# A change to a kernel

A Trainium2 kernel in Tile. Each change is traced through the code before it is run; then its result is given, and at the end why.

## The inputs

From the reference program:

~~~python
D_MODEL = 1024
BATCH = 1
SEQ = 512
DEPTH = 2
N_A_LAYERS = DEPTH // 2
N_B_LAYERS = DEPTH - N_A_LAYERS
SSM_GROUP = 16
SSM_GROUPS = D_MODEL // SSM_GROUP
SSM_STATE = 64
SSM_CHUNK = 128
DT_MIN = 1e-3
DT_MAX = 1e-1
HEAD_DIM = 64
N_HEADS = D_MODEL // HEAD_DIM
N_KV_HEADS = N_HEADS // 4
GQA_GROUP = N_HEADS // N_KV_HEADS
WINDOW = 128
ATTN_BLOCK = 128
ROPE_THETA = 500000.0
ROT_DIM = HEAD_DIM // 4
D_FF = 4 * D_MODEL
PLE_DIM = 256
RMS_EPS = 1e-6
NEG_INF = -1e30
RET_HEADS = 8
RET_DK = 64
RET_DV = 128
RET_CHUNK = 128
CONV_W = 1024
CONV_K = 3
MLA_HEADS = 8
MLA_NOPE = 128
MLA_ROPE = 64
MLA_DV = 128
Q_LORA = 384
KV_LORA = 256
ROPE_BASE = 10000.0
EPS = 1e-6
N_EVEN = (DEPTH + 1) // 2
N_ODD = DEPTH // 2
RET_QK = RET_HEADS * RET_DK
RET_V = RET_HEADS * RET_DV
EVEN_SPLITS = (RET_QK, RET_QK, RET_V, RET_V, CONV_W, CONV_W, CONV_W, CONV_W)
EVEN_IN = sum(EVEN_SPLITS)
EVEN_MIX = RET_V + CONV_W
MLA_QK = MLA_NOPE + MLA_ROPE
MLA_V = MLA_HEADS * MLA_DV
def setup_inputs(seed=0):
    out = dict(first_inputs(seed))
    for name, value in second_inputs(seed + 1).items():
        if name != "x":
            out[name + "_2"] = value
    return out
def setup_inputs(seed=0):
    import zlib
    import numpy as np
    out = dict(_drawn_inputs(seed))
    spreads = {}
    factors = {'norm_mix': 3.442,
     'ssm_lambda_re': 8.0,
     'kv_norm': 5.161,
     'attn_sinks': 3.323,
     'norm_ple': 8.0,
     'post_norm_2': 2.852,
     'even_conv_b_2': 8.0,
     'ret_gn_2': 5.016,
     'q_a_norm_2': 8.0,
     'kv_a_norm_2': 4.708}
    for name, (base, spread) in spreads.items():
        noise = np.random.default_rng([zlib.crc32(name.encode()), seed]).standard_normal(out[name].shape)
        drawn = base * np.exp(spread * noise) if base else spread * noise
        out[name] = __import__('jax').numpy.asarray(drawn.astype(out[name].dtype))
    for name, factor in factors.items():
        out[name] = (out[name] * factor).astype(out[name].dtype)
    return out
~~~

## The kernel

This version passes the check below. Parts that the changes do not touch are left out, as marked.

~~~python
import math
from contextlib import ExitStack
import numpy as np
import concourse.bass as bass
import concourse.tile as tile
from concourse import mybir
F32 = mybir.dt.float32
F32R = mybir.dt.float32r
I32 = mybir.dt.int32
AF = mybir.ActivationFunctionType
ALU = mybir.AluOpType
AX = mybir.AxisListType
PSUM = bass.MemoryType.PSUM
DRAM = bass.MemoryType.DRAM
P = 128
S = 512
D = 1024
EPS = 1e-6
NT = D // P
# ... lines 20 to 24 left out
def _weight_chunks(a):
    out = []
    def k8(w, m, k0=0):
        out.append(_tiles(w, [(k, m) for k in range(k0, k0 + 8)]))
    def wo_half(w, k0, mps):
        for mp in mps:
            out.append(_tiles(w, [(k0 + k, mp * 2 + m) for m in range(2) for k in range(4)]))
# ... lines 32 to 57 left out
    for kh in range(2):
# ... lines 59 to 71 left out
        for kp in range(4):
# ... lines 73 to 87 left out
    for m in range(14):
        k8(oin, m)
    qb = a["w_qb_2"][0].reshape(384, 8, 192)
    qb = np.concatenate([qb[:, :, 128:].reshape(384, 512), qb[:, :, :128].reshape(384, 1024)], axis=1)
    kvb = a["w_kvb_2"][0].reshape(256, 8, 256)
    kn = np.ascontiguousarray(kvb[:, :, :128]).reshape(256, 1024)
    vv = np.ascontiguousarray(kvb[:, :, 128:]).reshape(256, 1024)
    for ch in range(2):
        out.append(np.concatenate([vv[k * P:(k + 1) * P, ch * 512:(ch + 1) * 512] for k in range(2)], axis=1))
    for m in range(2):
        out.append(_tiles(qb, [(k, m * 2 + j) for j in range(2) for k in range(3)]))
# ... lines 99 to 108 stand in the diff
_COLS = {n: 8 * i for i, n in enumerate(_GAINS)}
_COLS["sinks"] = 8 * len(_GAINS)
_COLS["inv"] = _COLS["sinks"] + 16
_COLS["sgn"] = _COLS["inv"] + 1
# ... lines 113 to 115 left out
def _consts(a):
    c = np.zeros((P, _NCST), np.float32)
    def put(n, v):
        v = np.asarray(v, np.float32).reshape(-1, P).T
# ... lines 120 to 135 left out
    half = np.arange(P) % 32
# ... lines 137 to 142 left out
def _shape_consts():
    idn = np.eye(P, dtype=np.float32)
# ... lines 145 to 149 left out
    prev = np.where(k > q, 0.0, -1e30).astype(np.float32)
    kc0 = np.concatenate([idn, bones, dmask], axis=1)
    inv = (np.float32(500000.0) ** (-(np.arange(0, 16, 2, dtype=np.float32)) / np.float32(16))).astype(np.float32)
    ang = (np.arange(S, dtype=np.float32)[:, None] * inv[None, :]).astype(np.float32).astype(np.float64)
    cosT = np.ones((P, S), np.float32)
    sinT = np.zeros((P, S), np.float32)
# ... lines 156 to 160 left out
    kc1 = np.concatenate([prev, caus, cosT, sinT], axis=1)
    kc2 = caus
    lg = np.log1p(-np.exp2(-5.0 - np.arange(8)))
    rel = np.arange(S)[None, :] - r[:, None]
    dec = np.where(rel >= 0, np.exp(lg[:, None, None] * np.maximum(rel, 0)) * 0.125, 0.0).astype(np.float32)
    return kc0, kc1, kc2, dec
def pack(a):
    a = {k: np.asarray(v) for k, v in a.items()}
    ch = _weight_chunks(a)
    wts = np.zeros((len(ch), P, 1024), np.float32)
# ... lines 171 to 175 left out
    xs = xc[:, ::-1].transpose(1, 4, 3, 2, 0).reshape(P, 4096)
    xt = x.reshape(64, 8, 8, P).transpose(3, 2, 1, 0).reshape(P, 8, S)
    p0 = a["p"][0, 0].reshape(64, 8, 2, P).transpose(3, 2, 1, 0).reshape(P, 2 * S)
    p1 = a["p"][1, 0].T.reshape(2, P, S).transpose(1, 0, 2).reshape(P, 2 * S)
    pT = np.concatenate([p0, p1], axis=1)
    def gn(v):
        return v.reshape(2, 32, 64).transpose(0, 2, 1).reshape(P, 32)
    lre, lim = gn(a["ssm_lambda_re"][0]), gn(a["ssm_lambda_im"][0])
    ldt = gn(np.broadcast_to(a["ssm_log_dt"][0][:, None], (64, 64)))
    def gnh(v):
        return v.reshape(2, 32, 64, 16).transpose(0, 2, 1, 3).reshape(P, 512)
    br, bi = gnh(a["ssm_b_re"][0]), gnh(a["ssm_b_im"][0])
    cr, ci = (gnh(a[k][0].transpose(0, 2, 1)) for k in ("ssm_c_re", "ssm_c_im"))
    g0 = gnh(np.broadcast_to(a["norm_mix"][0].reshape(64, 1, 16), (64, 64, 16)))
# ... lines 190 to 196 stand in the diff
        self.tc, self.nc, self.io, self.widths = tc, tc.nc, io, widths
        self.es = es
        self.n = 0
        self.wraw = self.pool("wraw", 3)
        self.wh = self.pool("wh", 4)
        self.wl = self.pool("wl", 4)
        self.cp = self.pool("cp", 1)
        self.sqp = self.pool("sqp", 2)
        self.wi_dma = 0
        self.wi_split = 0
        self.wi = 0
        self.raw, self.HL = {}, {}
        self.pend, self.late, self.hold = [], [], False
        self.low, self.look = self.nc.vector, 2
    def pool(self, name, bufs, space=None, es=None, side=None):
        kw = {} if space is None else {"space": space}
        if side is not None:
            kw["side"] = side
        return (es or self.es).enter_context(self.tc.tile_pool(name=name, bufs=bufs, **kw))
    def nm(self, s="t"):
        self.n += 1
        return f"{s}_{self.n}"
    def T(self, pool, shape, tag, dt=F32, **kw):
        return pool.tile(shape, dt, tag=tag, name=self.nm(tag), **kw)
# ... lines 221 to 228 left out
    def _split_high(self):
# ... lines 230 to 235 left out
        self.nc.scalar.activation(H[:, :w], t[:, :w], AF.Copy)
        self.HL[i] = (H, L)
        self.wi_split += 1
        return lambda: self.low.tensor_tensor(L[:, :w], t[:, :w], H.bitcast(F32)[:, :w], ALU.subtract)
    def _split_to(self, j):
        while self.wi_split <= min(j, len(self.widths) - 1):
            self._split_high()()
# ... lines 243 to 257 stand in the diff
    def defer(self, fn):
        self.pend.append(fn)
    def flush(self):
        if self.hold:
            return
        todo, self.late, self.pend = self.late + self.pend, [], []
        for fn in todo:
            nxt = fn()
            if nxt is not None:
                self.late.append(nxt)
    def finish(self):
        self._split_to(self.wi + 2)
        while self.pend or self.late:
            self.flush()
    def g(self, name, m):
        c = _COLS[name] + m
        return self.cst[:, c:c + 1]
    def split(self, src, pool, tag, gain=None, n=S):
        nc = self.nc
        H = self.T(pool, [P, n], tag + "h", F32R)
        L = self.T(pool, [P, n], tag + "l", F32R)
        if gain is None:
            nc.scalar.activation(H, src, AF.Copy)
            nc.vector.tensor_tensor(L, src, H.bitcast(F32), ALU.subtract)
        else:
            nc.scalar.activation(H, src, AF.Copy, scale=gain)
            nc.vector.scalar_tensor_tensor(L, src, gain, H.bitcast(F32), ALU.mult, ALU.subtract)
        return H, L
    def split2(self, src, pool, tag, gain=None):
        H = self.T(pool, [P, S], tag + "h", F32R)
        L = self.T(pool, [P, S], tag + "l", F32R)
        if gain is None:
            self.nc.scalar.activation(H, src, AF.Copy)
        else:
            self.nc.scalar.activation(H, src, AF.Copy, scale=gain)
        def low():
            if gain is None:
                self.nc.vector.tensor_tensor(L, src, H.bitcast(F32), ALU.subtract)
            else:
                self.nc.vector.scalar_tensor_tensor(L, src, gain, H.bitcast(F32), ALU.mult, ALU.subtract)
        return (H, L), low
    def mm3(self, ps, W, ti, x, first, last):
        H, L = W
        mm = self.nc.tensor.matmul
        wh, wl = H[:, ti * P:(ti + 1) * P], L[:, ti * P:(ti + 1) * P]
        mm(ps, wh, x[0], start=first, stop=False)
        mm(ps, wh, x[1], start=False, stop=False)
        mm(ps, wl, x[0], start=False, stop=last)
    def mm3r(self, ps, x, blk, W, c0, n, first, last):
        H, L = W
        mm = self.nc.tensor.matmul
        xh, xl = x[0][:, blk * P:(blk + 1) * P], x[1][:, blk * P:(blk + 1) * P]
        mm(ps, xh, H[:, c0:c0 + n], start=first, stop=False)
        mm(ps, xh, L[:, c0:c0 + n], start=False, stop=False)
        mm(ps, xl, H[:, c0:c0 + n], start=False, stop=last)
    def newton(self, pool, x, tag, n):
        v = self.nc.vector
        y = self.T(pool, [P, n], tag + "y")
        t = self.T(pool, [P, n], tag + "t")
        v.tensor_scalar(y.bitcast(I32), x.bitcast(I32), -0.5, 1597463007.0, ALU.mult, ALU.add)
        for _ in range(3):
            v.tensor_tensor(t, y, y, ALU.mult)
# ... lines 320 to 326 stand in the diff
            nc.scalar.activation(ss, src, AF.Square, **kw)
# ... lines 328 to 338 stand in the diff
        self.ps = k.T(self.psum, [P, S], self.tag)
# ... lines 340 to 347 stand in the diff
        self.tok = k.newton(k.sm, ms, "nr", 4)
        rs = [self.tok]
        if self.ss2 is not None:
            t = k.T(k.sm, [P, 4], "nt2")
            v.tensor_tensor(t, self.tok, self.tok, ALU.mult)
            v.tensor_tensor(t, t, self.ps[:, 4:8], ALU.mult)
            ms2 = k.T(k.sm, [P, 4], "nms2")
            v.tensor_scalar(ms2, t, 1.0 / self.d, EPS, ALU.mult, ALU.add)
            r2 = k.newton(k.sm, ms2, "nr2", 4)
            self.tok2 = k.T(k.sm, [P, 4], "ntok2")
# ... lines 358 to 360 left out
        for r in rs:
            dg = k.T(k.sm, [P, S], "dg", bufs=2)
            v.tensor_tensor(dg.rearrange("p (b c) -> p b c", b=4), k.idn.unsqueeze(1).broadcast_to([P, 4, P]),
                            r.unsqueeze(2).broadcast_to([P, 4, P]), ALU.mult)
            self.dgs.append(dg)
    def stage2(self):
        k, nc = self.k, self.k.nc
        out = []
        for i, dg in enumerate(self.dgs):
            ps = self.ps if i == 0 else k.T(self.psum, [P, S], self.tag)
            nc.tensor.matmul(ps, k.onesm, dg, start=True, stop=True)
            B = k.T(k.sm, [P, S], "r1B" if len(self.dgs) > 1 and i == 0 else "rB", bufs=1 if len(self.dgs) > 1 and i == 0 else 3)
            nc.scalar.activation(B, ps, AF.Copy)
            out.append(B)
# ... lines 375 to 399 stand in the diff
            hook(ms[-1])
def _pp(k, l, psum, pool, xpool, scr):
    nc = k.nc
    pt = k.T(pool, [P, 2, S], "pt", bufs=1)
    nc.sync.dma_start(pt, k.io["pT"].rearrange("p (l j s) -> p l j s", l=2, j=2)[:, l])
# ... lines 405 to 412 left out
    lows = [k._split_high() for _ in range(2)]
# ... lines 414 to 419 left out
    for mq in range(2):
        W = k.wnext(1024)
# ... lines 422 to 429 left out
def _s5(k, open_y, ppd, kpd):
    nc, io = k.nc, k.io
    v, pl, ac, te = nc.vector, nc.gpsimd, nc.scalar, nc.tensor
    with ExitStack() as es:
# ... lines 434 to 448 left out
        with es1:
# ... lines 450 to 501 left out
            Z = k.T(so, [P, 2, 32, 65], "Z")
# ... lines 503 to 787 left out
        for mp in range(4):
# ... lines 789 to 805 left out
def _ple(k, l, xs, norm, psum, fin, es, ppd):
# ... lines 807 to 813 left out
    def ev(m, ps):
# ... lines 815 to 817 left out
        def rest():
            nc.vector.tensor_tensor(z, z, pps[m], ALU.mult)
            if l == 0:
                hn = k.T(k.hp, [P, S], "h", bufs=9)
                nc.vector.tensor_tensor(hn.rearrange("p (c t) -> p t c", t=8),
                                        k.h[m].rearrange("p (t c) -> p t c", t=8),
                                        z.rearrange("p (t c) -> p t c", t=8), ALU.add)
                k.h[m] = hn
            else:
                nc.vector.tensor_tensor(k.h[m], k.h[m], z, ALU.add)
            return fin(m)
        return rest
    for m in range(4):
# ... lines 831 to 844 stand in the diff
def _swa(k, xk, ss, fin, es):
    nc, io = k.nc, k.io
    v, pl, ac, te = nc.vector, nc.gpsimd, nc.scalar, nc.tensor
    pool = k.pool("swa", 1, es=es)
    kc = k.T(pool, [P, 2 * P + 2 * S], "kc1")
    nc.scalar.dma_start(kc, io["kc1"])
    mk = k.T(pool, [P, 2 * P], "mk", F32R)
    v.tensor_copy(mk, kc[:, 0:2 * P])
    cosT, sinT = kc[:, 2 * P:2 * P + S], kc[:, 2 * P + S:]
    sc = 0.125
    c_s = _COLS["sinks"]
    with ExitStack() as es1:
        pm = k.pool("swp", 3, PSUM, es=es1)
        norm = _Norm(k, ss, D, pm, "mm")
        kraw = []
        Ws = [k.wnext(1024) for _ in range(2)]
        for m in range(2):
            kraw.append(k.T(pm, [P, S], "mm", bufs=3))
# ... lines 863 to 875 stand in the diff
            for b in range(4):
                for kk in range(4):
                    k.mm3r(vps[b], xk[kh * 4 + kk], b, W, kk * 256, 256, kh == 0 and kk == 0, kh == 1 and kk == 3)
            if kh == 0:
                norm.stage2()
# ... lines 881 to 888 stand in the diff
            ac.activation(V[:, b], vps[b], AF.Copy, scale=norm.tok[:, b:b + 1])
        kd = [k.T(pool, [P, S], f"kd{g}") for g in range(4)]
        for g in range(4):
            src = kt[g // 2][64 * (g % 2):64 * (g % 2) + 64]
            for hf in range(2):
# ... lines 894 to 913 stand in the diff
            dst = [pA[:, 0:128], pA[:, 128:384], pB[:, 0:256], pB[:, 256:512]]
            for b in range(4):
                k0 = max(b - 1, 0) * P
                te.matmul(dst[b], q[lo:lo + 64, b * P:(b + 1) * P], kk[lo:lo + 64, k0:(b + 1) * P],
                          start=True, stop=False)
# ... lines 919 to 925 stand in the diff
            v.tensor_reduce(mx[:, 1:2], pA[:, 128:384], AX.X, ALU.max)
            v.tensor_reduce(mx[:, 2:4], pB.rearrange("p (b c) -> p b c", b=2), AX.X, ALU.max)
            nm = k.T(pool, [P, 4], "nmx", bufs=2)
# ... lines 929 to 934 stand in the diff
                ac.activation(pt[:, cols[b][0]:cols[b][1]], dst[b], AF.Exp, bias=nm[:, b:b + 1], scale=sc,
                              accum_out=dn[:, b:b + 1])
            ek = k.T(pool, [P, 4], "ek", bufs=2)
            ac.activation(ek, nm, AF.Exp, bias=sk)
            def norm_p():
                v.tensor_tensor(dn, dn, ek, ALU.add)
                v.reciprocal(dn, dn)
                for b in range(4):
                    w = pt[:, cols[b][0]:cols[b][1]]
                    v.tensor_scalar(w, w, dn[:, b:b + 1], None, ALU.mult)
            return pt, norm_p
        def transp(pt):
            tA = k.T(pm, [P, S], "tp", bufs=3)
# ... lines 948 to 953 stand in the diff
            return sT
        ops = {}
        def pv(hh, sT):
            j, r = hh // 2, hh % 2
            if r == 0:
                ops[j] = k.T(pm, [P, S], "tp", bufs=3)
            ps = ops[j]
            g = hh // 4
            for b in range(4):
                o = ps[64 * r:64 * r + 64, b * P:(b + 1) * P]
                if b > 0:
# ... lines 965 to 974 stand in the diff
                    k.mm3(pss[mi], W, mi * 4 + kk, os_[k0 + kk], kk == 0, kk == 3)
            def ev(mp=mp, pss=pss):
                rests = []
                for mi in range(2):
                    m = mp * 2 + mi
                    v.tensor_tensor(k.h[m], k.h[m], pss[mi], ALU.add)
                    if k0:
                        rests.append(fin(m))
                if k0:
                    return lambda: [f() for f in rests] and None
            if k0:
                k.defer(ev)
            else:
                ev()
# ... lines 989 to 1015 stand in the diff
def _tables(k, pool):
    nc, io = k.nc, k.io
    v = nc.vector
    pi = k.T(k.sqp, [P, S], "sq").bitcast(I32)
    nc.scalar.dma_start(pi, io["pos"])
    cosT = k.T(pool, [P, S], "cosT")
    sinT = k.T(pool, [P, S], "sinT")
    v.tensor_copy(sinT, pi)
    v.tensor_scalar(sinT, sinT, k.g("inv", 0), None, ALU.mult)
    kk = k.T(k.sqp, [P, S], "sq")
    _reduce(nc, cosT, sinT, kk)
    nc.scalar.activation(sinT, cosT, AF.Sin)
    nc.scalar.activation(cosT, cosT, AF.Sin, scale=0.5)
# ... lines 1029 to 1032 left out
def _even(k, xs, norm, cosT, sinT, psum, es, ys, ss, residual):
    nc, io = k.nc, k.io
    v, pl, ac, te = nc.vector, nc.gpsimd, nc.scalar, nc.tensor
    mix = [None] * 16
    with ExitStack() as es1:
        pool = k.pool("ev", 1, es=es1)
        pm = psum
        qk = ys
        rc = k.T(pool, [P, S], "rc")
        rs = k.T(pool, [P, S], "rs")
# ... lines 1043 to 1112 left out
        prev = None
        sgs = {}
        for hh in range(8):
            W = k.wnext(1024)
# ... lines 1117 to 1130 left out
            prev = (hh, rn)
        def w_out(kh, before_last=None):
            for m in range(8):
                if m == 1:
                    continue
                ms = [0, 1] if m == 0 else [m]
                Ws = [k.wnext(1024) for _ in ms]
                pss = [k.T(psum, [P, S], "mm") for _ in ms]
                for kk in range(8):
                    if kk == 7 and m == 0 and before_last:
                        before_last()
                    for W, ps in zip(Ws, pss):
                        k.mm3(ps, W, kk, mix[kh * 8 + kk], kk == 0, kk == 7)
                def ev(ms=ms, pss=pss):
                    for m, ps in zip(ms, pss):
                        if kh == 0:
# ... lines 1147 to 1153 stand in the diff
    with ExitStack() as es1:
        pool = k.pool("evc", 2, es=es1)
        pm = psum
        rr = k.T(pool, [P, S], "rr", bufs=1)
        pl.tensor_tensor(rr, rB, rB, ALU.mult)
        for f in range(8):
# ... lines 1160 to 1162 left out
            for part in range(4):
                W = k.wnext(1024)
# ... lines 1165 to 1167 left out
                def ev(part=part, ps=ps, u=u, y=y, t=t, f=f):
# ... lines 1169 to 1175 left out
                    elif part == 2:
                        v.tensor_tensor(t, ps, rB, ALU.mult)
                        pl.tensor_tensor(y, y, t, ALU.mult)
                    else:
                        g = k.T(pool, [P, S], "cg")
                        v.tensor_tensor(g, ps, rB, ALU.mult)
                        ac.activation(g, g, AF.Silu)
                        v.tensor_tensor(y, y, g, ALU.mult)
                        mix[8 + f] = k.split(y, k.x, "xa")
                k.defer(ev)
        k.finish()
# ... lines 1187 to 1200 stand in the diff
        nc.scalar.dma_start(kc, io["kc2"])
        mk = k.T(pool, [P, P], "mk", F32R)
        v.tensor_copy(mk, kc)
        cqs, cks = [], []
        krp = k.T(k.x, [P, S], "xah")
        rc = k.T(pool, [P, S], "rc")
        rs = k.T(pool, [P, S], "rs")
        with ExitStack() as es1:
            pm = k.pool("odp", 8, PSUM, es=es1)
            norm = _Norm(k, ss, D, pm, "mm")
            ssq = k.T(k.sm, [P, S], "ss", bufs=3)
# ... lines 1212 to 1215 left out
            def ev(m, ps):
# ... lines 1217 to 1229 left out
                else:
                    t = k.T(k.sqp, [P, S], "sq")
                    v.tensor_tensor(t, ps, norm.B, ALU.mult)
                    ac.activation(gate[m - 6], t, AF.Silu)
            def hook(m):
# ... lines 1235 to 1237 left out
                    nq.stage1()
                elif m == 9:
                    nq.stage2()
                elif m == 10:
# ... lines 1242 to 1253 stand in the diff
            for ch in range(2):
                W = k.wnext(1024)
                for b in range(4):
                    ps = k.T(pm, [P, S], "tp", bufs=3)
                    for kk in range(2):
                        k.mm3r(ps, cks[kk], b, W, kk * S, S, kk == 0, kk == 1)
                    ac.activation(V[:, b, ch * S:(ch + 1) * S], ps, AF.Copy, scale=nk.tok[:, b:b + 1])
            qr = []
            pend = None
            for mp in range(2):
                W = k.wnext(768)
                for mi in range(2):
                    ps = k.T(pm, [P, S], "tp", bufs=3)
                    for kk in range(3):
                        k.mm3(ps, W, mi * 3 + kk, cqs[kk], kk == 0, kk == 2)
                    if pend:
# ... lines 1270 to 1276 stand in the diff
                if hh % 2 == 0:
                    Wc["q"] = k.wnext(768)
                mi = hh % 2
                ps = k.T(pm, [P, S], "mm2", bufs=2)
                for kk in range(3):
                    k.mm3(ps, Wc["q"], mi * 3 + kk, cqs[kk], kk == 0, kk == 2)
                if hh % 2 == 0:
                    Wc["k"] = k.wnext(512)
                ps2 = k.T(pm, [P, S], "mm2", bufs=2)
                for kk in range(2):
                    k.mm3(ps2, Wc["k"], mi * 2 + kk, cks[kk], kk == 0, kk == 1)
# ... lines 1288 to 1293 left out
            def scores(hh):
                lo = 64 * (hh % 2)
                tl = {j: k.T(pm, [P, S], "sc", bufs=3) for j in range(3)}
                dst = [None] * 4
# ... lines 1298 to 1306 left out
            def softmax(dst):
                pt = k.T(pool, [P, 1280], "pt", bufs=2)
                nm = k.T(pool, [P, 4], "mx", bufs=2)
                dn = k.T(pool, [P, 4], "dn", bufs=2)
                for b in (3, 2, 1, 0):
                    v.tensor_reduce(nm[:, b:b + 1], dst[b], AX.X, ALU.max)
                    v.tensor_scalar(nm[:, b:b + 1], nm[:, b:b + 1], -sc, None, ALU.mult)
                    ac.activation(pt[:, offs[b]:offs[b] + (b + 1) * P], dst[b], AF.Exp, bias=nm[:, b:b + 1],
                                  scale=sc, accum_out=dn[:, b:b + 1])
                v.reciprocal(dn, dn)
                for b in range(4):
                    w = pt[:, offs[b]:offs[b] + (b + 1) * P]
                    v.tensor_scalar(w, w, dn[:, b:b + 1], None, ALU.mult)
                return pt
            def transp(pt):
                out = []
                for kb in range(4):
                    n = 4 - kb
                    tp = k.T(pm, [P, S], "tp", bufs=3)
                    for b in range(kb, 4):
                        te.transpose(tp[:, (b - kb) * P:(b - kb + 1) * P],
                                     pt[:, offs[b] + kb * P:offs[b] + (kb + 1) * P], k.idn)
                    s = k.T(pool, [P, n * P], f"sT{kb}")
                    if kb % 2 == 0:
                        v.tensor_copy(s, tp[:, :n * P])
                    else:
                        ac.activation(s, tp[:, :n * P], AF.Copy)
                    out.append(s)
                return out
            def pv(hh, sT):
                ps = k.T(pm, [P, S], "tp", bufs=3)
                for b in range(4):
                    for kb in range(b + 1):
                        te.matmul(ps[:, b * P:(b + 1) * P], V[:, kb, hh * P:(hh + 1) * P],
                                  sT[kb][:, (b - kb) * P:(b - kb + 1) * P], start=kb == 0, stop=kb == b)
# ... lines 1342 to 1359 stand in the diff
            prev = None
            for hh in range(8):
                d = scores(hh)
                if prev is not None:
                    sT = transp(prev)
                cur = softmax(d)
                if hh + 2 < 8:
                    proj(hh + 2)
                else:
                    out_first(hh - 6)
# ... lines 1370 to 1404 stand in the diff
    i0, i1 = stages.index(start), stages.index(stop)
    run = stages[i0:i1 + 1]
    with ExitStack() as es:
        es.enter_context(tc.manual_schedule())
        k = _K(tc, io, widths, es)
        v, pl, ac, te = nc.vector, nc.gpsimd, nc.scalar, nc.tensor
        dp = k.pool("dram", 1, DRAM)
# ... lines 1412 to 1417 stand in the diff
        ac.dma_start(kc, io["kc0"])
        k.idn, k.bones, k.dmask = kc[:, 0:P], kc[:, P:2 * P], kc[:, 2 * P:]
        k.idnr = k.T(k.cp, [P, P], "idnr", F32R)
        v.tensor_copy(k.idnr, k.idn)
        k.onesm = k.T(k.cp, [P, P], "ones")
        v.memset(k.onesm, 1.0)
        k.onesc = k.onesm[:, 0:1]
        gfp = k.T(k.cp, [P, 8], "gfp")
        v.tensor_tensor(gfp, k.cst[:, _COLS["norm_final"]:_COLS["norm_final"] + 8],
                        k.cst[:, _COLS["pre0"]:_COLS["pre0"] + 8], ALU.mult)
# ... lines 1428 to 1436 left out
        state = {}
        es_x = ExitStack()
        es_h = [None]
# ... lines 1440 to 1442 left out
        def fin(gain, tag):
            ss = new_ss()
            xs = [None] * 8
            state["ss"], state["xs"] = ss, xs
            def f(m):
                h = k.h[m]
                xs[m], low = k.split2(h, k.x, tag, gain=k.g(gain, m))
                def rest():
                    low()
                    k.ss_add(ss, h, m == 0)
                return rest
# ... lines 1454 to 1456 left out
        def load_h(src, bufs=9):
            es_h[0] = ExitStack()
            k.hp = k.pool(k.nm("hp"), 1, es=es_h[0], side="right")
            k.h = []
            for m in range(8):
                t = k.T(k.hp, [P, S], "h", bufs=bufs)
                ac.dma_start(t, src[m])
                k.h.append(t)
# ... lines 1465 to 1528 left out
        if "swa" in run:
            def swa(f):
                xs, ss = state["xs"], state["ss"]
# ... lines 1532 to 1536 left out
        if "ple1" in run or start == "even":
            ss1, ss2 = new_ss(), new_ss()
            xe = [None] * 8
            def fin_e(m):
                h = k.h[m]
                xe[m], low = k.split2(h, k.x, "xb", gain=gfp[:, m:m + 1])
                def rest():
# ... lines 1544 to 1547 left out
                return rest
# ... lines 1549 to 1553 left out
        if stop in stages[:6]:
            for m in range(8):
                nc.sync.dma_start(out[m], k.h[m])
            es_h[0].close()
# ... lines 1558 to 1569 stand in the diff
            es_h[0].close()
            with ExitStack() as e2:
                pm = k.pool("evp", 8, PSUM, es=e2)
                yp = k.pool("yp", 1, es=e2)
                ys = [k.T(yp, [P, S], f"y{m}") for m in range(8)]
                ss = new_ss()
                n = _Norm(k, ss1, D, pm, "mm", ss2=ss2)
                def residual():
                    load_h(hd, bufs=8)
                    for m in range(8):
# ... lines 1580 to 1602 stand in the diff
    import concourse.bacc as _bacc
    import concourse.tile as _tile
    from concourse.bass_utils import run_bass_kernel_spmd as _run
    arrs, widths = pack(inputs)
    nc = _bacc.Bacc("TRN2", target_bir_lowering=False, num_devices=1)
    arrays, io = {}, {}
# ... lines 1609 to 1617 stand in the diff
~~~

## The check

Each version is built for the chip and then run in the instruction-level simulator with its race detector on. The run must end, and the outputs must be finite and agree with the reference within bounds. A version can fail by a data race, a semaphore race, a deadlock, NaN or inf, wrong values, a read of memory that it has not written, or a refusal by the build. The simulator fills memory that was never written with NaN and refuses most reads of bytes that still belong to an earlier tile. Tile gives a tile its slot at its first write; tiles of one tag take their slots in the order in which the code first writes them, while other ready work may be reordered; a deadlock over slots is found when the kernel is built.

## Change 1, to the kernel above

~~~diff
--- before.py
+++ after.py
@@ -99,10 +99,10 @@
     for hp in range(4):
         out.append(_tiles(qb, [(k, 4 + hp * 2 + j) for j in range(2) for k in range(3)]))
         out.append(_tiles(kn, [(k, hp * 2 + j) for j in range(2) for k in range(2)]))
-    wo_half(a["odd_w_out_2"][0], 0, range(2))
-    wo_half(a["odd_w_out_2"][0], 4, range(2))
-    for m in range(4, 8):
-        k8(a["odd_w_out_2"][0], m)
+    oo = a["odd_w_out_2"][0]
+    for k0, half in ((0, 0), (0, 1), (4, None), (6, None)):
+        for kp, hf in ([(k0, half), (k0 + 2, half)] if half is not None else [(k0, 0), (k0, 1)]):
+            out.append(np.concatenate([oo[k * P:(k + 1) * P, hf * 512:(hf + 1) * 512] for k in (kp, kp + 1)], axis=1))
     return out
 _GAINS = ["norm_mlp0", "norm_ple0", "kv_norm", "norm_mix1", "norm_mlp1", "norm_ple1", "norm_final",
           "pre0", "post0", "pre1", "post1", "qa", "kva", "gn", "cw0", "cw1", "cw2", "cb"]
@@ -190,7 +190,8 @@
     s5p = np.concatenate([lre, lim, ldt, br, bi, g0, cr, ci], axis=1)
     kc0, kc1, kc2, dec = _shape_consts()
     pos = np.ascontiguousarray(np.broadcast_to(a["positions_2"].reshape(1, S), (P, S))).astype(np.int32)
-    r = dict(wts=wts, xs=xs, xt=xt, pT=pT, s5p=s5p, cst=_consts(a), kc0=kc0, kc1=kc1, kc2=kc2, dec=dec, pos=pos)
+    gpost = np.broadcast_to(a["post_norm_2"][1][None, :], (P, D))
+    r = dict(gpost=gpost, wts=wts, xs=xs, xt=xt, pT=pT, s5p=s5p, cst=_consts(a), kc0=kc0, kc1=kc1, kc2=kc2, dec=dec, pos=pos)
     return {k: np.ascontiguousarray(v) for k, v in r.items()}, widths
 class _K:
     def __init__(self, tc, io, widths, es):
@@ -243,15 +244,18 @@
     def w_ahead(self):
         self._dma_to(self.wi + 2)
         self._split_to(self.wi)
-    def wnext(self, width):
+    def wnext(self, width, side=None):
         i = self.wi
         assert self.widths[i] == width, (i, self.widths[i], width)
         lows = []
         while self.wi_split <= min(i + self.look, len(self.widths) - 1):
             lows.append(self._split_high())
         self.flush()
-        for f in lows:
-            f()
+        if side is not None:
+            side.extend(lows)
+        else:
+            for f in lows:
+                f()
         self._dma_to(i + self.look + 2)
         self.wi += 1
         return self.HL.pop(i)
@@ -320,7 +324,7 @@
             v.scalar_tensor_tensor(t, t, -0.5, x, ALU.mult, ALU.mult)
             v.scalar_tensor_tensor(y, t, 1.5, y, ALU.add, ALU.mult)
         return y
-    def ss_add(self, ss, src, first, gain=None):
+    def ss_add(self, ss, src, first, gain=None, last=False):
         nc = self.nc
         kw = {} if gain is None else {"scale": gain}
         if first:
@@ -328,11 +332,14 @@
         else:
             sq = self.T(self.sqp, [P, S], "sq")
             nc.scalar.activation(sq, src, AF.Square, **kw)
-            nc.gpsimd.tensor_tensor(ss, ss, sq, ALU.add)
+            if last:
+                self.rest = sq
+            else:
+                nc.gpsimd.tensor_tensor(ss, ss, sq, ALU.add)
 class _Norm:
-    def __init__(self, k, ss, d, psum, psum_tag, pre=None, ss2=None):
+    def __init__(self, k, ss, d, psum, psum_tag, ss2=None, rest=None):
         self.k, self.ss, self.d, self.psum, self.tag = k, ss, d, psum, psum_tag
-        self.ss2 = ss2
+        self.ss2, self.rest = ss2, rest
         self.B = None
     def stage1(self):
         k, nc = self.k, self.k.nc
@@ -340,8 +347,10 @@
         srcs = [self.ss] + ([self.ss2] if self.ss2 is not None else [])
         for i, s in enumerate(srcs):
             for b in range(4):
-                nc.tensor.matmul(self.ps[:, i * 4 + b:i * 4 + b + 1], s[:, b * P:(b + 1) * P], k.onesc,
-                                 start=True, stop=True)
+                o = self.ps[:, i * 4 + b:i * 4 + b + 1]
+                nc.tensor.matmul(o, s[:, b * P:(b + 1) * P], k.onesc, start=True, stop=self.rest is None)
+                if self.rest is not None:
+                    nc.tensor.matmul(o, self.rest[:, b * P:(b + 1) * P], k.onesc, start=False, stop=True)
         v = nc.vector
         ms = k.T(k.sm, [P, 4], "nms")
         v.tensor_scalar(ms, self.ps[:, 0:4], 1.0 / self.d, EPS, ALU.mult, ALU.add)
@@ -375,25 +384,26 @@
         self.B = out[0]
         if len(out) > 1:
             self.B2 = out[1]
-def _dense(k, psum, tag, xs, n, evac, norm=None, order=None, hook=None):
-    order = order or list(range(8))
+def _dense(k, psum, tag, xs, n, evac, norm=None, hook=None, g=2, pre=None):
     if norm is not None:
         k.hold = True
-    for m0 in range(0, n, 1):
-        if m0 == 1:
-            continue
-        ms = [0, 1] if m0 == 0 and n > 1 else [m0]
+    groups = [list(range(g))] + [[m] for m in range(g, n)]
+    for i, ms in enumerate(groups):
+        look, k.look = k.look, min(k.look, 4 - len(ms))
         Ws = [k.wnext(1024) for _ in ms]
+        k.look = look
         pss = [k.T(psum, [P, S], tag) for _ in ms]
-        for j, kk in enumerate(order):
+        for kk in range(8):
+            if pre is not None and i == 0:
+                pre(kk)
             for W, ps in zip(Ws, pss):
-                k.mm3(ps, W, kk, xs[kk], j == 0, j == 7)
+                k.mm3(ps, W, kk, xs[kk], kk == 0, kk == 7)
         for m, ps in zip(ms, pss):
             k.defer(lambda m=m, ps=ps: evac(m, ps))
         if norm is not None:
-            if m0 == 0:
+            if i == 0:
                 norm.stage1()
-            elif m0 == 2:
+            elif i == 1:
                 norm.stage2()
                 k.hold = False
         if hook is not None:
@@ -831,14 +841,17 @@
         load(m)
     _dense(k, psum, "mm", xs, 8, ev, norm, hook=lambda m: load(m + 3))
     k.finish()
-def _rope(k, pool, ps, rc, rs, out):
+def _rope(k, pool, ps, rc, rs, out, late=False):
     nc = k.nc
     raw = k.T(pool, [P, S], "raw", bufs=3)
     for q in range(4):
         o = 32 * (q ^ 1)
         nc.scalar.activation(raw[o:o + 32], ps[32 * q:32 * q + 32], AF.Copy)
-    nc.vector.tensor_tensor(out, ps, rc, ALU.mult)
+    if not late:
+        nc.vector.tensor_tensor(out, ps, rc, ALU.mult)
     def rest():
+        if late:
+            nc.vector.tensor_tensor(out, ps, rc, ALU.mult)
         nc.vector.tensor_tensor(raw, raw, rs, ALU.mult)
         nc.gpsimd.tensor_tensor(out, out, raw, ALU.add)
     return rest
@@ -863,13 +876,13 @@
         for kk in range(8):
             for m in range(2):
                 k.mm3(kraw[m], Ws[m], kk, xk[kk], kk == 0, kk == 7)
+        xq = [k.split(k.h[m], k.x, "xb", gain=k.g("norm_mix1", m)) for m in range(8)]
         norm.stage1()
         rc = k.T(pool, [P, S], "rc")
         rs = k.T(pool, [P, S], "rs")
         kt = [k.T(pool, [P, S], f"kt{m}") for m in range(2)]
         later = []
         V = k.T(pool, [P, 4, 256], "V")
-        xq = []
         vps = [k.T(pm, [P, 256], "tp", bufs=3) for _ in range(3)] + [k.T(pm, [P, 256], "sc", bufs=2)]
         for kh in range(2):
             W = k.wnext(1024)
@@ -881,8 +894,6 @@
                 v.tensor_tensor(rc, cosT, norm.B, ALU.mult)
                 v.tensor_tensor(rs, sinT, norm.B, ALU.mult)
                 later = [_rope(k, pool, kraw[m], rc, rs, kt[m]) for m in range(2)]
-            for m in range(kh * 4, kh * 4 + 4):
-                xq.append(k.split(k.h[m], k.x, "xb", gain=k.g("norm_mix1", m)))
         for f in later:
             f()
         for b in range(4):
@@ -894,20 +905,31 @@
                 nc.sync.dma_start(kd[g][64 * hf:64 * hf + 64], src)
         qs, os_ = {}, [None] * 8
         qp = {}
+        side = []
         def qproj(j, half):
             if half == 0:
-                qp[j] = (k.wnext(1024), k.T(pm, [P, S], "mm", bufs=3))
+                qp[j] = (k.wnext(1024, side), k.T(pm, [P, S], "mm", bufs=3))
             W, ps = qp[j]
             for kk in range(half * 4, half * 4 + 4):
                 k.mm3(ps, W, kk, xq[kk], kk == 0, kk == 7)
             if half == 1:
                 o = k.T(pool, [P, S], "q", bufs=3)
-                qs[j] = (o, _rope(k, pool, ps, rc, rs, o))
+                qs[j] = o
+                f = _rope(k, pool, ps, rc, rs, o, late=j > 1)
+                if j > 1:
+                    side.append(f)
+                else:
+                    f()
+                    run_side()
                 del qp[j]
+        def run_side():
+            for f in side:
+                f()
+            side.clear()
         def scores(hh):
             j, r = hh // 2, hh % 2
             lo = 64 * r
-            q = qs[j][0]
+            q = qs[j]
             kk = kd[hh // 4]
             pA = k.T(pm, [P, S], "sc", bufs=2)
             pB = k.T(pm, [P, S], "sc", bufs=2)
@@ -919,7 +941,7 @@
                 te.matmul(dst[b], k.idnr, mk[:, P:] if b == 0 else mk, start=False, stop=True)
             return pA, pB, dst
         cols = [(0, 128), (128, 384), (384, 640), (640, 896)]
-        def softmax(hh, sc_t):
+        def maxima(hh, sc_t):
             pA, pB, dst = sc_t
             mx = k.T(pool, [P, 4], "mx", bufs=2)
             v.tensor_reduce(mx[:, 0:1], pA[:, 0:128], AX.X, ALU.max)
@@ -929,6 +951,10 @@
             sk = k.cst[:, c_s + hh:c_s + hh + 1]
             v.tensor_scalar(nm, mx, sc, sk, ALU.mult, ALU.max)
             v.tensor_scalar(nm, nm, -1.0, None, ALU.mult)
+            return nm
+        def softmax(hh, sc_t, nm):
+            dst = sc_t[2]
+            sk = k.cst[:, c_s + hh:c_s + hh + 1]
             pt = k.T(pool, [P, 896], "pt", bufs=2)
             dn = k.T(pool, [P, 4], "dn", bufs=2)
             for b in range(4):
@@ -948,6 +974,8 @@
             tB = k.T(pm, [P, S], "tp", bufs=3)
             for i in range(7):
                 te.transpose((tA if i < 4 else tB)[:, (i % 4) * P:(i % 4 + 1) * P], pt[:, i * P:(i + 1) * P], k.idn)
+            return tA, tB
+        def evac_t(tA, tB):
             sT = k.T(pool, [P, 7, P], "sT", bufs=2)
             v.tensor_copy(sT[:, 0:4].rearrange("p a b -> p (a b)"), tA)
             ac.activation(sT[:, 4:7].rearrange("p a b -> p (a b)"), tB[:, 0:384], AF.Copy)
@@ -965,10 +993,11 @@
                     te.matmul(o, V[:, b - 1, 64 * g:64 * g + 64], sT[:, 2 * b - 1], start=True, stop=False)
                 te.matmul(o, V[:, b, 64 * g:64 * g + 64], sT[:, 2 * b], start=b == 0, stop=True)
             if r == 1:
-                os_[j] = k.split(ps, k.x, "xa")
+                os_[j], low = k.split2(ps, k.x, "xa")
+                side.append(low)
                 del ops[j]
         def wo(k0, mp):
-            W = k.wnext(1024)
+            W = k.wnext(1024, None if k0 else side)
             pss = [k.T(pm, [P, S], "mm", bufs=3) for _ in range(2)]
             for kk in range(4):
                 for mi in range(2):
@@ -989,27 +1018,27 @@
         for j in range(2):
             qproj(j, 0)
             qproj(j, 1)
-        for j in range(2):
-            qs[j][1]()
         prev = None
         for hh in range(16):
             t = scores(hh)
             if prev is not None:
-                sT = transp(prev)
-            pt, norm_p = softmax(hh, t)
+                tt = transp(prev)
+            nm = maxima(hh, t)
+            if prev is not None:
+                sT = evac_t(*tt)
+            pt, norm_p = softmax(hh, t, nm)
+            run_side()
             norm_p()
             j2 = hh // 2 + 2
             if j2 < 8:
                 qproj(j2, hh % 2)
             else:
                 wo(0, hh - 12)
-            if 2 < j2 < 9 and hh % 2 == 0:
-                qs[j2 - 1][1]()
             if prev is not None:
                 pv(hh - 1, sT)
             prev = pt
-        sT = transp(prev)
-        pv(15, sT)
+        pv(15, evac_t(*transp(prev)))
+        run_side()
         for mp in range(4):
             wo(4, mp)
         k.finish()
@@ -1147,7 +1176,7 @@
                             ac.activation(ys[m], ps, AF.Copy)
                         else:
                             v.tensor_tensor(ys[m], ys[m], ps, ALU.add)
-                            k.ss_add(ss, ys[m], m == 0)
+                            k.ss_add(ss, ys[m], m == 0, last=m == 7)
                 k.defer(ev)
         w_out(0, lambda: head_mix(*prev, sgs[7]))
         k.finish()
@@ -1187,14 +1216,14 @@
     residual()
     w_out(1)
     k.finish()
-def _odd(k, xs, ss, cosT, sinT, es, reload):
+def _odd(k, xs, ss, cosT, sinT, es, park, unload):
     nc, io = k.nc, k.io
     v, pl, ac, te = nc.vector, nc.gpsimd, nc.scalar, nc.tensor
     outer = k.pool("odo", 1, es=es)
     sc = 192.0 ** -0.5
     gate = [k.T(outer, [P, S], f"gate{m}") for m in range(8)]
     mix = [None] * 8
-    ys = [None] * 8
+    ys = {}
     with ExitStack() as esp:
         pool = k.pool("od", 1, es=esp)
         kc = k.T(pool, [P, P], "kc2")
@@ -1242,12 +1271,14 @@
                     nk.stage1()
                 elif m == 11:
                     nk.stage2()
-            _dense(k, pm, "mm", xs, 14, ev, norm, hook=hook)
+            _dense(k, pm, "mm", xs, 14, ev, norm, hook=hook, g=3, pre=lambda m: park(m, pm))
             k.finish()
+        unload()
+        pool0, pool = pool, k.pool("oda", 1, es=esp)
         with ExitStack() as es2:
             pm = k.pool("odp2", 2, PSUM, es=es2)
-            rc2 = k.T(pool, [P, S], "rc")
-            rs2 = k.T(pool, [P, S], "rs")
+            rc2 = k.T(pool0, [P, S], "rc")
+            rs2 = k.T(pool0, [P, S], "rs")
             v.tensor_tensor(rc2, cosT, nq.B, ALU.mult)
             v.tensor_tensor(rs2, sinT, nq.B, ALU.mult)
             V = k.T(pool, [P, 4, D], "V")
@@ -1270,7 +1301,7 @@
                         pend()
                     o = k.T(k.x, [P, S], "xah" if mp == 0 else "xal")
                     qr.append(o)
-                    pend = _rope(k, pool, ps, rc2, rs2, o)
+                    pend = _rope(k, pool0, ps, rc2, rs2, o)
             qn, kn = {}, {}
             Wc = {}
             def proj(hh):
@@ -1342,18 +1373,20 @@
                 t = k.T(pool, [P, S], "ot")
                 v.tensor_tensor(t, ps, gate[hh], ALU.mult)
                 mix[hh] = k.split(t, k.x, "xb")
-            def out_first(mp):
-                W = k.wnext(1024)
-                pss = [k.T(pm, [P, S], "mm2", bufs=2) for _ in range(2)]
-                for kk in range(4):
-                    for mi in range(2):
-                        k.mm3(pss[mi], W, mi * 4 + kk, mix[kk], kk == 0, kk == 3)
-                def ev_o():
-                    for mi in range(2):
-                        m = mp * 2 + mi
-                        ys[m] = k.T(outer, [P, S], f"gate{m}")
-                        ac.activation(ys[m], pss[mi], AF.Copy)
-                k.defer(ev_o)
+            Wo = []
+            def out_first(i):
+                hf = i // 2
+                k.flush()
+                if i % 2 == 0:
+                    Wo[:] = [k.wnext(1024) for _ in range(2)]
+                for b in (2 * (i % 2), 2 * (i % 2) + 1):
+                    ps = k.T(pm, [P, S], "mm2", bufs=2)
+                    for kk in range(4):
+                        k.mm3r(ps, mix[kk], b, Wo[kk // 2], kk % 2 * S, S, kk == 0, kk == 3)
+                    def ev_o(b=b, ps=ps):
+                        ys[b, hf] = k.T(outer, [P, S], f"gate{4 * hf + b}")
+                        ac.activation(ys[b, hf], ps, AF.Copy)
+                    k.defer(ev_o)
             proj(0)
             pend()
             proj(1)
@@ -1370,35 +1403,46 @@
                 if prev is not None:
                     pv(hh - 1, sT)
                 prev = cur
-            pv(7, transp(prev))
+            out_first(2)
+            sT = transp(prev)
+            out_first(3)
+            pv(7, sT)
             k.finish()
-    reload()
+    return ys, mix
+def _odd_out(k, ys, mix, hT, out, es):
+    nc, io = k.nc, k.io
+    v, pl, ac = nc.vector, nc.gpsimd, nc.scalar
     pm = k.pool("owp", 8, PSUM, es=es)
-    ssy = k.T(k.sm, [P, S], "ss", bufs=3)
-    n = _Norm(k, ssy, D, pm, "mm")
-    def add(m, ps, first, acc):
-        if acc:
-            v.tensor_tensor(ys[m], ys[m], ps, ALU.add)
-        else:
-            ys[m] = k.T(outer, [P, S], f"gate{m}")
-            ac.activation(ys[m], ps, AF.Copy)
-        k.ss_add(ssy, ys[m], first)
-    for mp in range(2):
+    pool = k.pool("ow", 2, es=es)
+    G = k.T(pool, [P, D], "G", bufs=1)
+    ac.dma_start(G, io["gpost"])
+    ps = {}
+    def part(W, b, hf, k0, last):
+        for kk in range(2):
+            k.mm3r(ps[b, hf], mix[k0 + kk], b, W, kk * S, S, not last and kk == 0, last and kk == 1)
+    for hf in range(2):
         W = k.wnext(1024)
-        pss = [k.T(pm, [P, S], "mm") for _ in range(2)]
-        for kk in range(4):
-            for mi in range(2):
-                k.mm3(pss[mi], W, mi * 4 + kk, mix[4 + kk], kk == 0, kk == 3)
-        for mi in range(2):
-            k.defer(lambda m=mp * 2 + mi, ps=pss[mi]: add(m, ps, m == 0, True))
-    for m in range(4, 8):
-        W = k.wnext(1024)
-        ps = k.T(pm, [P, S], "mm")
-        for kk in range(8):
-            k.mm3(ps, W, kk, mix[kk], kk == 0, kk == 7)
-        k.defer(lambda m=m, ps=ps: add(m, ps, False, False))
-    k.finish()
-    return ys, ssy, pm
+        for b in range(4):
+            ps[b, hf] = k.T(pm, [P, S], "mm")
+            part(W, b, hf, 4, False)
+    Ws = [k.wnext(1024) for _ in range(2)]
+    for b in range(4):
+        s2 = k.T(pool, [P, 2], "s2")
+        for hf in range(2):
+            part(Ws[hf], b, hf, 6, True)
+        for hf in range(2):
+            y = ys[b, hf]
+            v.tensor_tensor(y, y, ps[b, hf], ALU.add)
+            sq = k.T(k.sqp, [P, S], "sq")
+            ac.activation(sq, y, AF.Square, scale=1.0 / 32.0, accum_out=s2[:, hf:hf + 1])
+            pl.tensor_tensor(y, y, G[:, hf * S:(hf + 1) * S], ALU.mult)
+        ms = k.T(pool, [P, 1], "ms")
+        v.scalar_tensor_tensor(ms, s2[:, 0:1], EPS, s2[:, 1:2], ALU.add, ALU.add)
+        r = k.newton(pool, ms, "or", 1)
+        for hf in range(2):
+            y = ys[b, hf]
+            v.scalar_tensor_tensor(y, y, r, hT[b][:, hf * S:(hf + 1) * S], ALU.mult, ALU.add)
+            (nc.sync if hf == 0 else ac).dma_start(out[b, :, hf * S:(hf + 1) * S], y)
 def body(tc, io, out, widths, start="s5", stop="odd"):
     nc = tc.nc
     stages = ["s5", "mlp0", "ple0", "swa", "mlp1", "ple1", "even", "odd"]
@@ -1412,6 +1456,7 @@
         ppd = k.T(dp, [2, 8, P, S], "ppd")
         kpd = k.T(dp, [16, 8, 8, 240], "kpd")
         hd = k.T(dp, [8, P, S], "hd")
+        ht = k.T(dp, [4, P, D], "ht")
         k.cst = k.T(k.cp, [P, _NCST], "cst")
         ac.dma_start(k.cst, io["cst"])
         kc = k.T(k.cp, [P, 2 * P + 16], "kc0")
@@ -1558,12 +1603,12 @@
             es_x.close()
             return
         def finish(ys, ss, post, psum, each):
-            n = _Norm(k, ss, D, psum, "mm")
+            n = _Norm(k, ss, D, psum, "mm", rest=k.rest)
             n.stage1()
             n.stage2()
             for m in range(8):
                 v.scalar_tensor_tensor(ys[m], ys[m], k.g(post, m), n.B, ALU.mult, ALU.mult)
-                pl.tensor_tensor(k.h[m], k.h[m], ys[m], ALU.add)
+                v.tensor_tensor(k.h[m], k.h[m], ys[m], ALU.add)
                 each(m)
         cosT, sinT = _tables(k, k.pool("tab", 1))
         if "even" in run:
@@ -1580,23 +1625,30 @@
                         v.scalar_tensor_tensor(k.h[m], k.h[m], k.g("norm_final", m), n.B, ALU.mult, ALU.mult)
                 _even(k, xe, n, cosT, sinT, pm, e2, ys, ss, residual)
                 f = fin("pre1", "xb")
-                def each(m):
-                    f(m)()
-                    nc.gpsimd.dma_start(hd[m], k.h[m])
-                finish(ys, ss, "post0", pm, each)
+                finish(ys, ss, "post0", pm, lambda m: f(m)())
             if stop == "even":
                 for m in range(8):
                     nc.sync.dma_start(out[m], k.h[m])
                 es_h[0].close()
                 es_x.close()
                 return
-        else:
-            for m in range(8):
-                nc.gpsimd.dma_start(hd[m], k.h[m])
-        es_h[0].close()
+        def park(m, psum):
+            tp = k.T(psum, [P, 4, P], "mm")
+            for b in range(4):
+                te.transpose(tp[:, b], k.h[m][:, b * P:(b + 1) * P], k.idn)
+            t = k.T(k.sm, [P, 4, P], "dg", bufs=2)
+            ac.activation(t, tp, AF.Copy)
+            nc.sync.dma_start(ht[:, :, m * P:(m + 1) * P].rearrange("b p c -> p b c"), t)
         with ExitStack() as e2:
-            ys, ss, pm = _odd(k, state["xs"], state["ss"], cosT, sinT, e2, lambda: load_h(hd, bufs=8))
-            finish(ys, ss, "post1", pm, lambda m: nc.sync.dma_start(out[m], k.h[m]))
+            ys, mix = _odd(k, state["xs"], state["ss"], cosT, sinT, e2, park, lambda: es_h[0].close())
+            es_h[0] = ExitStack()
+            hp = k.pool("htp", 4, es=es_h[0], side="right")
+            hT = []
+            for b in range(4):
+                t = k.T(hp, [P, D], "hT")
+                ac.dma_start(t, ht[b])
+                hT.append(t)
+            _odd_out(k, ys, mix, hT, out, e2)
         es_h[0].close()
         es_x.close()
 def kernel(**inputs):
@@ -1609,9 +1661,9 @@
     for name, a in arrs.items():
         arrays[f"in_{name}"] = a
         io[name] = nc.dram_tensor(f"in_{name}", a.shape, mybir.dt.from_np(a.dtype), kind="ExternalInput").ap()
-    out = nc.dram_tensor("out_0", (NT, P, S), F32, kind="ExternalOutput").ap()
+    out = nc.dram_tensor("out_0", (4, P, D), F32, kind="ExternalOutput").ap()
     with _tile.TileContext(nc) as tc:
         body(tc, io, out, widths)
     r = _run(nc, [arrays], core_ids=[0])
     y = np.asarray(r.results[0]["out_0"])
-    return np.ascontiguousarray(y.reshape(D, S).T).reshape(1, S, D)
+    return y.reshape(1, S, D)
~~~

### Trace

1. Hunk list.
- `_weight_chunks`: the last eight chunks become [128, 1024] row-major slabs of `odd_w_out_2`.
- `pack`: new input `gpost`.
- `wnext`: optional `side` list that takes the low-half closures.
- `ss_add` and `_Norm`: `last` and `rest`; a second accumulating matmul per column.
- `_dense`: first group of size `g`, `look` clamped, `pre(kk)`, stage2 at group 1.
- `_rope`: `late`.
- `_swa`: all `xq` splits move before `norm.stage1()`; `side`/`run_side`; `maxima`/`softmax` and `transp`/`evac_t` divided; `os_` by `split2`.
- `_even`: `last=m == 7`.
- `_odd`: `park`, `unload`, pool `oda`, token-major `out_first`, keys `ys[b, hf]`.
- `_odd_out`: eight PSUM banks, pool `ow`, `G`, per-token norm.
- `body`: DRAM tile `ht`, pool `htp`, output (4, P, D); the host drops its transpose.

2. Weight order. The generator gives (k 0,1; half 0), (2,3; 0), (0,1; 1), (2,3; 1), (4,5; 0), (4,5; 1), (6,7; 0), (6,7; 1). `out_first(0)` takes two chunks and reads `Wo[kk // 2]` at `kk % 2 * S`, so kk=3 reads the second chunk at 512. `out_first(2)` takes the half-1 pair. `_odd_out` takes (4,5) for hf 0 and 1, then the (6,7) pair. All eight are consumed, each 1024 wide, which satisfies the width assertion.

3. Does `side` leave an L half unwritten at a matmul? Chunk i+2's low enters `side` at `wnext(i)`. Pre-loop, `qproj(j, 1)` calls `run_side()`. At hh=0 `qproj(2,0)` appends; hh=1 runs it before its own `qproj(2,1)`. Chunk i+2 is first used at least two wnexts later. At hh=12..15 each `wo(0, ..)` appends and the next trip runs it; hh=15's is run by the `run_side()` before `wo(4,0)`. Raw buffers: i+2 (low pending), i+3, i+4 make three, the size of `wraw`. Every L is traced before its reader.

4. Late rope. `qs[2]` closes at hh=1, runs at hh=2, is read at hh=4. `qs[7]` closes at hh=11, runs at hh=12, is read at hh=14. The `q` slot for j=2 is first written at hh=2, after scores(1), the last reader of q0. The projection's `mm` bank is read by that closure before the next `mm` tile is filled.

5. `tp` has three banks. `pv(1)` at hh=2 leaves its low read pending; at hh=3 `transp` takes tA and tB, so exactly three are held. `evac_t` and `run_side` are traced before `pv(2)` takes another. At the end, `ops[7]`, tA and tB are three again, since `ops[6]`'s low ran at hh=15. `os_[3]` comes from pv(7) at hh=8, its low at hh=9, read by `wo` at hh=12. No cycle appears.

6. The moved `xq`: eight pairs of tag `xb` in `k.x` are now written before the V matmuls read `xk`. If `xk` itself had tag `xb` with eight slots, `xq[4]`'s low on the Vector queue would wait for V's second half, which stands behind `norm.stage2()`, which needs that same queue: a cycle. The tag given to ple0's `fin` and the size of `k.x` are left out. The printed code alternates tags: `os_` is `xa` while `xq` lives, `fin_e` is `xb`, even's mix is `xa`. Choosing `xb` for `xq` fits `xk` in `xa`, but nothing printed settles it. This remains an open risk.

7. `_Norm` with `rest`. For each b, a start matmul sets column b, then at once a non-start matmul adds onto it. The Trainium skill's PSUM page says a first_mm clears the bank's bits but not its data; the next b's start therefore harms nothing finished. `k.rest` is a `sq` tile from m=7, the last `ev`, traced by `k.finish()` before `finish` reads it, with no later `sq` between. The sum holds all eight terms.

8. `_dense` with g=3. Entering with chunks w, w+1, w+2 split, `look` is 1: the third wnext splits w+3, giving four in `wh`, and loads through w+5. Group 1 has look 2 and splits w+4 and w+5, both already loaded; their slots come from group 0's finished matmuls. In PSUM `mm`, first writes go park0, three accumulators, park1..4, which fills eight; park5 needs park0's ScalarE copy, traced earlier. Tile allocates from a free pool, so the held accumulators do not block park6. `norm.ps` and m=3's bank follow. Evacuations are held until stage2 and then flushed by the next wnext.

9. Park layout. `tp[:, b]` is h[m]'s block transposed: token on the partition, feature m*128+c along the row. The DMA stores it at ht[b, p, m*P+c], and `hT[b]` reads [token, feature]. Copies use a 2 KiB `dg` slot, as the norm does. The reload goes through a Tile DRAM tile, so completion of the writes is waited for. h is closed only after `k.finish()`.

10. `out_first` banks: `mm2` has two. Each call begins with `k.flush()`, so both earlier banks are evacuated before new ones are written. `ys` reuses gates: hf 0 overwrites gate0..3 after pv(3) is traced. hf 1's gate4,5 are written at `out_first(3)`'s flush, after pv(5); gate6,7 at the final finish, after `pv(7,sT)`. No gate is lost.

11. `_odd_out`. Eight `mm` tiles fill eight banks after `odp2` closes. `part(...,4,False)` starts only at kk=0; `part(...,6,True)` starts nowhere and stops at kk=1, and each group owns its bank. The two Squares scaled by 1/32 sum to the mean over 1024; EPS is added once. y*G, then y*r+hT, matches the old post norm plus residual. GpSimd touches only SBUF. The output is token-major, agreeing with `y.reshape(1, S, D)`.

12. Space and pools. h (16 to 18 KiB) now coexists with `od` and the gates, while V, pt and sT move to `oda`, opened after `unload`. The right-side stack closes independently of the left. The dense phase could come fairly near the limit, but the left-out allocations prevent a total. The later phase holds the same set as before.

13. Weighing. Indices, slots, flags and layouts close. The riskiest printed access is the pending L half in `side`, closed in the loop by `run_side()` before each `qproj`/`wo`. Unseen are the `xk` tag (a deadlock if shared) and the dense-phase space (a build refusal). The forecast is a pass.

Verdict before the run: it passes the check (chance of passing: 77 in 100).

### Result

The version passed the check.

## Why change 1 passed

A near version deadlocked:

~~~text
DeadlockException: Deadlock detected!
Tile wraw_2742_14481 (needed by I-14482, InstDMACopy from kernel.py::227) is waiting for a slot of tag 'wraw' of pool 'wraw' (bufs=3); all of that tag's slots are held by wraw_2703_14312, wraw_2706_14318, wraw_2739_14475.
Tile mm2_2727_14420 (needed by I-14421, InstMatmult from kernel.py::314) is waiting for a slot of tag 'mm2' of pool 'odp2' (bufs=2); all of that tag's slots are held by mm2_2707_14320, mm2_2708_14333.
If the tiles on a line above must be live at the same time, raise bufs= for their tag or give some of them another tag.
  line 1665, in kernel: with _tile.TileContext(nc) as tc:
~~~

From that version to this one:

~~~diff
--- before.py
+++ after.py
@@ -1377,4 +1377,5 @@
             def out_first(i):
                 hf = i // 2
+                k.flush()
                 if i % 2 == 0:
                     Wo[:] = [k.wnext(1024) for _ in range(2)]
@@ -1405,5 +1406,4 @@
             out_first(2)
             sT = transp(prev)
-            k.flush()
             out_first(3)
             pv(7, sT)
~~~

The tightest place is the token-major `out_first`. Tag `mm2` has `bufs=2`, and each call fills two `mm2` tiles (the two values of `b`) whose evacuations are only deferred. Calls 0 and 2 reach `k.wnext(1024)`, which flushes. Calls 1 and 3 fetch no weights, so they have no flush of their own.

`k.flush()` at the head of `out_first` puts the pending `ev_o` copies ahead of the next matmuls. The near version flushed by hand only between `out_first(2)` and `out_first(3)`, so the call at hh=7, `out_first(1)`, had nothing before it. The message shows that state: `mm2_2727_14420`, needed by a matmult, waits while both slots are held by `mm2_2707_14320` and `mm2_2708_14333`. The consecutive names fit the two tiles of `out_first(0)`. Their copies were traced only later: on ScalarE they stand behind the split in `pv(6, sT)`, which waits for matmuls that stand behind the one that waits for their slots, and that closes the cycle. The `wraw` line is likely a consequence: the weight pipeline stalled behind the same wait.

The rule, from the code and the message, is that, with each engine's order fixed by `tc.manual_schedule()`, a deferred evacuation must be traced before the matmul that needs its slot when the copy would otherwise stand, on its engine, behind work that waits for that matmul or for what follows it. The build finds this deadlock, so nothing of the near version reaches a chip.

The trace in hindsight. The forecast was right. Step 10 decided it: "Each call begins with `k.flush()`, so both earlier banks are evacuated before new ones are written". That is exactly what the near version lacked at `out_first(1)`. Step 13 ranked the pending L half in `side` as riskiest instead; the near run points to `mm2`, though the trace had closed both.

Recounted and holding: three `tp` banks in step 5, 1+3+4 = 8 banks before park5 in step 8, eight weight chunks in step 2, and the gate order in step 10.

Steps 6 and 12 rested on left-out lines. The pass settles both doubts for this build: no cycle through the tag of `xk`, and no refusal for space.

To carry over. When a deferred evacuation was flushed only by the weight fetch and a change adds calls that fetch no weights, count each call's new tiles against `bufs` and find the flush that precedes every call, not only the last one.
